# A change to a kernel

A Trainium2 kernel in raw Bass. Each change is traced through the code before it is run; then its result is given, and at the end why.

## The inputs

From the reference program:

~~~python
D_MODEL = 1024
BATCH = 1
SEQ = 256
DEPTH = 2
DEC_BATCH = 1
DEC_SEQ = 1024
PAST_LEN = 256
GRID_W = 64
HEAD_DIM = 64
A_HEADS = 8
A_KV_HEADS = 2
A_GROUP = A_HEADS // A_KV_HEADS
A_WIDTH = A_HEADS * HEAD_DIM
B_HEADS = 4
B_QK_DIM = 32
B_V_DIM = 64
B_WIDTH = B_HEADS * B_V_DIM
C_HEADS = 4
C_DK = 32
C_DV = 64
C_WIDTH = C_HEADS * C_DV
GATE_RANK = 16
GLA_TAU = 16.0
CHUNK = 64
D_MIX = A_WIDTH + B_WIDTH + C_WIDTH
Q_BLOCK = 128
ROPE_THETA = 10000.0
EPS = 1e-6
IN_SIZES = (A_WIDTH, A_KV_HEADS * HEAD_DIM, A_KV_HEADS * HEAD_DIM,
            B_HEADS * 2 * B_QK_DIM, B_HEADS * 2 * B_QK_DIM, B_WIDTH,
            C_HEADS * C_DK, C_HEADS * C_DK, C_WIDTH, 2 * GATE_RANK, D_MIX)
IN_WIDTH = sum(IN_SIZES)
kernel_name = 'hybrid_diffusion_parallel_heads_step'
~~~

The reference program's inputs, by name, type and shape:

~~~text
x_prompt: float32 [1, 256, 1024]
x_sample: float32 [1, 1024, 1024]
c: float32 [1, 1024]
cache_a_k: float32 [1, 2, 2, 256, 64]
cache_a_v: float32 [1, 2, 2, 256, 64]
cache_b_k: float32 [1, 2, 4, 256, 64]
cache_b_v: float32 [1, 2, 4, 256, 64]
state_c_fwd: float32 [1, 2, 4, 32, 64]
state_c_bwd: float32 [1, 2, 4, 32, 64]
c_ctx: float32 [1024]
w_mod: float32 [2, 1024, 3072]
b_mod: float32 [2, 3072]
g_pre: float32 [2, 1024]
g_post: float32 [2, 1024]
w_in: float32 [2, 1024, 3104]
w_out: float32 [2, 1024, 1024]
a_q_gain: float32 [2, 64]
a_k_gain: float32 [2, 64]
b_lambda_q1: float32 [2, 32]
b_lambda_k1: float32 [2, 32]
b_lambda_q2: float32 [2, 32]
b_lambda_k2: float32 [2, 32]
b_out_gain: float32 [2, 64]
c_gate_w_fwd: float32 [2, 16, 128]
c_gate_b_fwd: float32 [2, 128]
c_gate_w_bwd: float32 [2, 16, 128]
c_gate_b_bwd: float32 [2, 128]
c_out_gain: float32 [2, 64]
~~~

## The kernel

This version passes the check below. Parts that the changes do not touch are left out, as marked.

~~~python
from contextlib import ExitStack
import concourse.bass as bass
from concourse import mybir
F32 = mybir.dt.float32
F32R = mybir.dt.float32r
ACT = mybir.ActivationFunctionType
ALU = mybir.AluOpType
AX_X = mybir.AxisListType.X
P = 128
D_MODEL = 1024
DEPTH = 2
SEQ, DEC_SEQ, PAST = 256, 1024, 256
# ... lines 13 to 15 left out
B_HEADS, B_QK, B_V = 4, 32, 64
C_HEADS, C_DK, C_DV = 4, 32, 64
RANK, TAU = 16, 16.0
EPS = 1e-6
ROPE_THETA = 10000.0
KD = D_MODEL // P
TS = DEC_SEQ // P
TP = SEQ // P
T = TS + TP
TOK = T * P
NB = 512
# ... lines 27 to 34 left out
RING = 12
STAGES = 4
def tile_rows(t):
    return slice(t * P, (t + 1) * P)
# ... lines 39 to 45 left out
class ProjectionFront:
    def __init__(self, nc, ctx, l, io, per, s):
        self.l, self.io, self.per, self.s = l, io, per, s
        self.stage = ctx.enter_context(nc.sbuf_tensor("w_stage", [P, STAGES, NB], F32))
        self.xs = ctx.enter_context(nc.sbuf_tensor("x_tiles", [P, 2, D_MODEL], F32))
        self.xn = ctx.enter_context(nc.sbuf_tensor("x_normed", [P, D_MODEL], F32))
        self.ss = ctx.enter_context(nc.sbuf_tensor("x_stats", [P, 3, T], F32))
        self.tp = [ctx.enter_context(nc.psum_tensor(f"h_tr{i}", [P, KD, P], F32)) for i in range(2)]
# ... lines 54 to 63 left out
    def load_w(self, sp, first, end):
        s = self.s
        for n in range(first, min(end, KD * len(BLOCKS))):
# ... lines 67 to 72 left out
    def square(self, act, t):
        s, ss = self.s, self.ss
        act.wait_ge(s[f"p_x{t % 2}"], 16 * (t // 2 + 1))
        if t:
            act.wait_ge(s["p_turned"], t)
        act.activation(self.xn[:, :], self.xs[:, t % 2, :], ACT.Square, accum_out=ss[:, 0, t:t + 1]).then_inc(s["p_sq"], 1)
        act.wait_ge(s["p_sq"], t + 1)
        act.activation(ss[:, 1, t:t + 1], ss[:, 0, t:t + 1], ACT.Sqrt, bias=self.per["eps"][:, :],
                       scale=1.0 / D_MODEL).then_inc(s["p_std"], 1)
    def norm_x(self, dve, t):
        s, ss = self.s, self.ss
        dve.wait_ge(s["p_std"], t + 1)
        dve.reciprocal(ss[:, 2, t:t + 1], ss[:, 1, t:t + 1]).then_inc(s["p_rstd"], 1)
        dve.wait_ge(s["p_rstd"], t + 1)
        dve.tensor_scalar(self.xn[:, :], self.xs[:, t % 2, :], ss[:, 2, t:t + 1], None, ALU.mult).then_inc(s["p_xn"], 1)
    def turn(self, pe, t):
        s = self.s
        pe.wait_ge(s["p_xn"], t + 1)
        if t >= 2:
            pe.wait_ge(s["p_h32"], t - 1)
        for k in range(KD):
            mm = pe.transpose(self.tp[t % 2][:, k, :], self.xn[:, k * P:(k + 1) * P], self.per["ident"][:, :])
# ... lines 95 to 109 stand in the diff
        lams = sb("mod_lams", [P, 4, B_QK])
        prod = sb("mod_prod", [P, 2, B_QK])
        dots = sb("mod_dots", [P, 2])
        lam_c = sb("mod_lam_c", [P, 2])
        mod = sb("mod_cols", [P, 2, NT])
        one_scale = sb("mod_one_scale", [P, 2, KD])
        bcols = sb("mod_bcols", [P, NT + 2 * KD])
        acc = [ctx.enter_context(nc.psum_tensor(f"mod_acc{i}", [P, NB], F32)) for i in range(2)]
        tr = ctx.enter_context(nc.psum_tensor("mod_tr", [P, NB], F32))
        col = ctx.enter_context(nc.psum_tensor("mod_col", [P, NT, 4], F32))
        block = ctx.enter_context(nc.Block())
        def layer(ap):
            return ap[bass.ds(l, 1)]
        @block.sync
        def _(sp):
            def load_w(i):
                c, k0 = i // 2, (i % 2) * KH
                if i >= WST:
                    sp.wait_ge(s["m_lo"], i - WST + 1)
                src = io["w_mod"][bass.ds(l, 1), k0 * P:(k0 + KH) * P, c * NB:(c + 1) * NB]
                sp.dma_start(wst[:, i % WST, :, :], src.rearrange("a (k p) n -> p (a k) n", p=P)).then_inc(s[f"m_w{i % WST}"], 16)
            for i in range(WST):
                load_w(i)
            sp.dma_start(rows[0:NT, :], layer(io["b_mod"]).rearrange("a (m p) -> (a m) p", p=P)).then_inc(s["m_small"], 16)
            sp.dma_start(rows[NT:NT + KD, :], layer(io["g_pre"]).rearrange("a (m p) -> (a m) p", p=P)).then_inc(s["m_small"], 16)
            sp.dma_start(rows[NT + KD:, :], layer(io["g_post"]).rearrange("a (m p) -> (a m) p", p=P)).then_inc(s["m_small"], 16)
            for i, name in enumerate(("b_lambda_q1", "b_lambda_k1", "b_lambda_q2", "b_lambda_k2")):
                sp.dma_start(lams[:, i, :], layer(io[name]).broadcast_to([P, B_QK])).then_inc(s["m_small"], 16)
            for i, name in enumerate(("a_q_gain", "a_k_gain", "b_out_gain", "c_out_gain")):
                sp.dma_start(per["gains"][:, i, :], layer(io[name]).broadcast_to([P, HEAD_DIM])).then_inc(s["m_small"], 16)
            sp.dma_start(lam_c[:, :], layer(io["lam_consts"]).broadcast_to([P, 2])).then_inc(s["m_small"], 16)
            C = C_HEADS * C_DK
            gw = per["gate_w"]
            sp.dma_start(gw[0:RANK, 0:C], layer(io["c_gate_w_fwd"]).rearrange("a r c -> (a r) c")).then_inc(s["m_small"], 16)
            sp.dma_start(gw[RANK:2 * RANK, C:2 * C], layer(io["c_gate_w_bwd"]).rearrange("a r c -> (a r) c")).then_inc(s["m_small"], 16)
            sp.dma_start(gw[2 * RANK:2 * RANK + 1, 0:C], layer(io["c_gate_b_fwd"])).then_inc(s["m_small"], 16)
            sp.dma_start(gw[2 * RANK:2 * RANK + 1, C:2 * C], layer(io["c_gate_b_bwd"])).then_inc(s["m_small"], 16)
            for i in range(WST, 2 * CH):
                load_w(i)
            f.load_x(sp, 0)
            f.load_x(sp, 1)
            f.load_w(sp, 0, STAGES)
        @block.tensor
        def _(pe):
            def turn(c):
                pe.wait_ge(s["m_evac"], c + 1)
                for m in range(MB):
                    mm = pe.transpose(col[:, c * MB + m, :], parts[:, c, m * P:(m + 1) * P], per["ident"][0:4, 0:4])
                mm.then_inc(s["m_turned"], 1)
            pe.wait_ge(s["m_cond"], 2)
            for i in range(2 * CH):
                c = i // 2
                pe.wait_ge(s["m_lo"], i + 1)
                if i % 2 == 0 and c >= 2:
# ... lines 164 to 198 stand in the diff
            do = Chain(dve, s["m_dve"])
# ... lines 200 to 228 stand in the diff
            return ctx.enter_context(nc.sbuf_tensor(name, shape, dt))
        h_hi = sb("h_hi", [P, KD, TOK], F32R)
        h_lo = sb("h_lo", [P, KD, TOK], F32R)
        w_hi = sb("w_hi", [P, RING, NB], F32R)
        w_lo = sb("w_lo", [P, RING, NB], F32R)
        stage, tp = f.stage, f.tp
        h32 = sb("h32", [P, KD, P])
        zt = sb("z_raw", [P, 3, NB])
# ... lines 237 to 239 left out
        zp = [ctx.enter_context(nc.psum_tensor(f"z_acc{i}", [P, NB], F32)) for i in range(4)]
        block = ctx.enter_context(nc.Block())
        Zs, Us = io["Zs"], io["Us"]
        NW = KD * len(BLOCKS)
        def group(t):
            return 0 if t < TS else 1
        uses = []
        for b, (kind, _, _) in enumerate(BLOCKS):
# ... lines 248 to 253 left out
        first_use = {b: min(i for i, u in enumerate(uses) if u[0] == b) for b in range(len(BLOCKS))}
        last_use = {b: max(i for i, u in enumerate(uses) if u[0] == b) for b in range(len(BLOCKS))}
        U_USE0 = first_use[len(BLOCKS) - 2]
        def new_stores(slot, i):
            return sum(2 for j in range(slot, i, 3) if j % T >= TS and BLOCKS[j // T][1] > 0)
        def tok_block(tb):
            return slice(tb * NB, min((tb + 1) * NB, TOK))
# ... lines 261 to 267 left out
        def _(sp):
            def store_z(b, t):
# ... lines 270 to 272 left out
                sp.dma_start(Zs[tile_rows(t), c0:c0 + NB], zo[:, i % 3, :]).then_inc(s[f"p_out{i % 3}"], 16)
                if t >= TS:
                    rows = slice((t - TS) * P, (t - TS + 1) * P)
# ... lines 276 to 281 left out
            def store_u(b, t):
# ... lines 283 to 286 left out
                sp.dma_start(Us[tile_rows(t), c0:c0 + NB], zo[:, i % 3, :]).then_inc(s[f"p_out{i % 3}"], 16)
# ... lines 288 to 307 left out
        def _(pe):
            def product(i, acc, lhs, rhs, b, w_first):
# ... lines 310 to 312 left out
                for k in range(KD):
# ... lines 314 to 317 left out
                    parts = ((h_hi, w_hi), (h_hi, w_lo), (h_lo, w_hi))
                    for q, (hh, ww) in enumerate(parts):
                        w_ap, h_ap = ww[:, slot, rhs if not w_first else lhs], hh[:, k, lhs if not w_first else rhs]
                        mm = pe.matmul(acc, w_ap if w_first else h_ap, h_ap if w_first else w_ap,
                                       start=(k == 0 and q == 0), stop=(k == KD - 1 and q == 2))
                        if last and q == 2 and k < KD - 1:
                            mm.then_inc(s["p_wfree"], 1)
                if last:
                    mm.then_inc(s["p_acc"], 1)
                else:
                    mm.then_inc(s["p_acc"], 1)
            f.turn(pe, 1)
            for i, (b, what, j) in enumerate(uses):
                acc = zp[i % 4]
# ... lines 332 to 344 left out
        def _(act):
            def hi_h(t):
                act.wait_ge(s["p_h32"], t + 1)
                act.copy(h_hi[:, :, tile_rows(t)], h32[:, :, :]).then_inc(s["p_hhi"], 1)
            def hi_w(n):
# ... lines 350 to 353 left out
                act.copy(w_hi[:, n % RING, 0:cols], stage[:, n % STAGES, 0:cols]).then_inc(s["p_whi"], 1)
            def evacuate(i):
                b, what, j = uses[i]
                act.wait_ge(s["p_acc"], i + 1)
                acc = zp[i % 4]
                if what == "z":
# ... lines 360 to 366 left out
                    act.copy(zt[:, i % 3, :], acc[:, :]).then_inc(s["p_ev"], 1)
                elif what == "u":
                    q = Z_BLOCKS * T + i - U_USE0
                    act.wait_ge(s[f"p_out{q % 3}"], 16 * len(range(q % 3, q, 3)))
                    act.activation(zo[:, q % 3, :], acc[:, :], ACT.Silu).then_inc(s["p_ev"], 1)
                elif what == "cv":
                    act.copy(per["cv"][:, j, :], acc[:, 0:2 * P]).then_inc(s["p_ev"], 1)
                else:
                    tb = tok_block(j)
                    rows = 2 * RANK if what == "lr" else P
                    dst = per["lrT"] if what == "lr" else per["cqT"] if what == "cT0" else per["ckT"]
                    act.copy(dst[0:rows, tb], acc[0:rows, 0:tb.stop - tb.start]).then_inc(s["p_ev"], 1)
# ... lines 379 to 409 left out
        def _(pool):
            for n in range(NW):
                cols = BLOCKS[n // KD][2]
                pool.wait_ge(s["p_whi"], n + 1)
                pool.tensor_tensor(w_lo[:, n % RING, 0:cols], stage[:, n % STAGES, 0:cols],
                                   w_hi[:, n % RING, 0:cols].bitcast(F32), ALU.subtract).then_inc(s["p_wlo"], 1)
        @block.vector
        def _(dve):
# ... lines 418 to 424 left out
                    ins = dve.tensor_scalar(h32[:, k, :], tp[t % 2][:, k, :], per["h_scale"][:, g, k:k + 1],
                                            per["h_shift"][:, g, k:k + 1], ALU.mult, ALU.add)
                ins.then_inc(s["p_h32"], 1)
            def lo_h(t):
                dve.wait_ge(s["p_hhi"], t + 1)
                dve.tensor_tensor(h_lo[:, :, tile_rows(t)], h32[:, :, :], h_hi[:, :, tile_rows(t)].bitcast(F32),
                                  ALU.subtract).then_inc(s["p_h"], 1)
# ... lines 432 to 447 left out
            def head_sums(i):
# ... lines 449 to 454 left out
                dve.tensor_reduce(hst[:, i % 2, 0, 0:heads], heads_view(tm[:, 0, 0:w], heads), AX_X,
                                  ALU.add).then_inc(s["p_hss"], 1)
# ... lines 457 to 508 left out
CHUNK = 64
NC_S, NC_P = DEC_SEQ // CHUNK, SEQ // CHUNK
S_SLOTS = NC_S + 1 + NC_P + 1
def gla_block(nc, l, io, per, mid, att, s):
    CD, CV = C_HEADS * C_DK, C_HEADS * C_DV
    with ExitStack() as ctx:
        def sb(name, shape, dt=F32):
            return ctx.enter_context(nc.sbuf_tensor(name, shape, dt))
        def ps(name):
            return ctx.enter_context(nc.psum_tensor(name, [P, NB], F32))
        oa2 = mid["oa"][:, :, :].rearrange("p t c -> p (t c)").rearrange("p (x t c) -> p x t c", x=2, t=T)
        ob2 = mid["ob"][:, :, :, :].rearrange("p a t c -> p (a t c)").rearrange("p (x t c) -> p x t c", x=2, t=T)
        gate, soft = oa2[:, 0, :, :], oa2[:, 1, :, :]
# ... lines 522 to 530 left out
        post = sb("post_by_row", [2 * KD, P])
# ... lines 532 to 537 left out
        def slot0(t):
            return 0 if t < TS else NC_S + 1
        def step_of(d, t, c):
            n = 2 * (t if t < TS else t - TS) + c
            chunks = NC_S if t < TS else NC_P
            return n if d == 0 else chunks - 1 - n
        backward = list(range(TS - 1, -1, -1)) + list(range(T - 1, TS - 1, -1))
        @block.sync
        def _(sp):
# ... lines 547 to 549 left out
            for d, name in enumerate(("state_c_fwd", "state_c_bwd")):
# ... lines 551 to 554 left out
            sp.dma_start(io["Gs"].rearrange("g (k p) -> (g k) p", p=P), post[:, :]).then_inc(s["g_stored"], 16)
# ... lines 556 to 559 left out
            for d, name in enumerate(("new_state_c_fwd", "new_state_c_bwd")):
# ... lines 561 to 565 left out
        def _(pe):
            pe.transpose(tr_ps[0:2 * KD, 0:P], per["post"][:, :, :].rearrange("p g k -> p (g k)"), per["ident"][:, :]).then_inc(s["g_postT"], 1)
            for i in range(T // 2):
                if i >= 2:
                    pe.wait_ge(s["g_min"], i - 1)
                for t in (2 * i, 2 * i + 1):
                    mm = pe.matmul(cum_ps[i % 2][:, (t % 2) * 2 * CD:(t % 2 + 1) * 2 * CD], per["lrT"][:, tile_rows(t)],
                                   per["gate_w"][:, :], start=True, stop=True)
# ... lines 574 to 579 stand in the diff
                    mm = pe.matmul(cum_ps[t % 2][:, d * P:(d + 1) * P], gate[:, t, d * CD:(d + 1) * CD], per["tri"][:, d, :],
                                   start=True, stop=True)
                mm.then_inc(s["g_cum"], 1)
            running_sums(0)
            running_sums(1)
            for t in range(T):
                b = t % 2
                pe.wait_ge(s["g_mul"], t + 1)
# ... lines 588 to 591 left out
                for d in range(2):
                    mm = pe.transpose(tr_ps[:, d * P:(d + 1) * P], kt[:, b, 1, d, :], per["ident"][:, :])
                mm.then_inc(s["g_tr"], 1)
# ... lines 595 to 606 left out
                for c in range(2):
                    rows = slice(c * CHUNK, (c + 1) * CHUNK)
                    for d in range(2):
                        mm = pe.matmul(ds_ps[c][:, d * CV:(d + 1) * CV], k2t[rows, b, d, :], per["cv"][rows, t, :],
                                       start=True, stop=True)
                mm.then_inc(s["g_ds"], 1)
# ... lines 613 to 615 left out
                for h in range(C_HEADS):
                    cols = slice(h * C_DV, (h + 1) * C_DV)
                    for d in range(2):
                        mm = pe.matmul(o_ps[:, cols], am[:, b, d, h, :], per["cv"][:, t, cols], start=(d == 0), stop=(d == 1))
                mm.then_inc(s["g_o"], 1)
            for n, t in enumerate(backward):
# ... lines 622 to 626 left out
                for c in range(2):
                    for d in range(2):
                        mm = pe.matmul(cum_ps[n % 2][c * CHUNK:(c + 1) * CHUNK, 0:CV], qt[:, t, d, c * CHUNK:(c + 1) * CHUNK],
                                       st[:, d, slot0(t) + step_of(d, t, c), :], start=(d == 0), stop=(d == 1))
                mm.then_inc(s["g_inter"], 1)
        @block.gpsimd
        def _(pool):
            def blockdiag(t):
# ... lines 635 to 638 left out
                for d in range(2):
                    ins = pool.tensor_tensor(qbd[:, b, d, :, :], qt[:, t, d, :].unsqueeze(1).broadcast_to([P, C_HEADS, P]),
                                             per["bdmask"][:, :].unsqueeze(2).broadcast_to([P, C_HEADS, P]), ALU.mult)
# ... lines 642 to 647 left out
        @block.scalar
        def _(act):
            do = Chain(act, s["g_act"])
            act.wait_ge(s["g_postT"], 1)
            act.copy(post[:, :], tr_ps[0:2 * KD, 0:P]).then_inc(s["g_post"], 1)
            for i in range(T // 2):
                act.wait_ge(s["g_pre"], i + 1)
                act.activation(soft[:, 2 * i:2 * i + 2, :], cum_ps[i % 2][:, :].rearrange("p (t c) -> p t c", t=2),
# ... lines 656 to 662 stand in the diff
                if t >= 2:
                    act.wait_ge(s["g_mul"], t - 1)
                cum = cum_ps[b][:, 0:2 * P].rearrange("p (d i) -> p d i", d=2)
                act.activation(ex[:, b, 0, :, :], cum, ACT.Exp, scale=1.0 / TAU)
                act.activation(ex[:, b, 1, :, :], cum, ACT.Exp, scale=-1.0 / TAU)
                do(act.mul(lc[:, b, 0, :], cum[:, 0, CHUNK - 1::CHUNK], 1.0 / TAU))
                do(act.mul(lc[:, b, 1, :], cum[:, 1, 0::CHUNK], 1.0 / TAU))
                act.activation(el[:, t, :, :], lc[:, b, :, :], ACT.Exp)
                for d in range(2):
                    for c in range(2):
                        cols = slice(c * CHUNK, (c + 1) * CHUNK)
                        ins = act.activation(ex[:, b, 2, d, cols], cum[:, d, cols], ACT.Exp, scale=-1.0 / TAU,
                                             bias=lc[:, b, d, c:c + 1])
                ins.then_inc(s["g_exp"], 1)
            exps(0)
            for t in range(T):
# ... lines 679 to 684 left out
                act.copy(k2t[:, b, :, :], tr_ps[:, 0:2 * P].rearrange("p (d f) -> p d f", d=2)).then_inc(s["g_k2t"], 1)
                act.wait_ge(s["g_o"], t + 1)
                act.copy(oi[:, t, :], o_ps[:, 0:CV]).then_inc(s["g_oi"], 1)
        @block.vector
        def _(dve):
# ... lines 690 to 692 left out
            for ap, value in ((kst["B"][:, :, ones0:ones1].bitcast(F32), 1.0), (kst["B"][:, :, ones1:].bitcast(F32), 0.0),
                              (qst["B"][:, :, ones0:].bitcast(F32), 0.0), (qst2[:, :, HEAD_DIM:].bitcast(F32), 0.0),
                              (v["A"][:, :, HEAD_DIM:], 1.0), (v["B"][:, :, HEAD_DIM:], 1.0)):
                dve.memset(ap, value).then_inc(s["a_ones"], 1)
            dve.memset(st[:, :, 0, :], 0.0).then_inc(s["g_zero"], 1)
            dve.memset(st[:, :, NC_S + 1, :], 0.0).then_inc(s["g_zero"], 1)
            for i in range(T // 2):
                dve.wait_ge(s["g_abs"], i + 1)
# ... lines 701 to 708 stand in the diff
                b = t % 2
                dve.wait_ge(s["g_exp"], t + 1)
                if t >= 2:
                    dve.wait_ge(s["g_at"], 2 * t - 2)
                q, k = both(per["cqT"][:, tile_rows(t)]), both(per["ckT"][:, tile_rows(t)])
                dve.scalar_tensor_tensor(out=qt[:, t, :, :], in0=q, scalar=float(C_DK) ** -0.5, in1=ex[:, b, 0, :, :],
                                         op0=ALU.mult, op1=ALU.mult).then_inc(s["g_qt"], 1)
                dve.tensor_tensor(kt[:, b, 0, :, :], k, ex[:, b, 1, :, :], ALU.mult)
                dve.tensor_tensor(kt[:, b, 1, :, :], k, ex[:, b, 2, :, :], ALU.mult).then_inc(s["g_mul"], 1)
            def advance(d, t, c):
                n = slot0(t) + step_of(d, t, c)
                do(dve.scalar_tensor_tensor(out=st[:, d, n + 1, :], in0=st[:, d, n, :], scalar=el[:, t, d, c:c + 1],
                                            in1=st[:, d, n + 1, :], op0=ALU.mult, op1=ALU.add))
            scale_qk(0)
            for t in range(T):
# ... lines 724 to 726 left out
                for d in range(2):
# ... lines 728 to 730 left out
                    dve.tensor_tensor(am[:, b, d, :, :], at_ps[d][:, :].rearrange("p (h i) -> p h i", h=C_HEADS),
                                      per["tri"][:, d, :].unsqueeze(1).broadcast_to([P, C_HEADS, P]),
                                      ALU.mult).then_inc(s["g_am"], 1)
                dve.wait_ge(s["g_ds"], t + 1)
                for c in range(2):
                    for d in range(2):
                        dst = st[:, d, slot0(t) + step_of(d, t, c) + 1, :].rearrange("p (h e) -> p h e", h=C_HEADS)
                        ins = dve.tensor_tensor(dst, ds_ps[c][:, d * CV:(d + 1) * CV].rearrange("p (h e) -> p h e", h=C_HEADS),
                                                per["bdmask"][:, :].unsqueeze(2).broadcast_to([P, C_HEADS, C_DV]), ALU.mult)
# ... lines 740 to 745 left out
            def join(n):
                t = backward[n]
                dve.wait_ge(s["g_inter"], n + 1)
                dve.tensor_tensor(oc[:, t, :], cum_ps[n % 2][:, 0:CV], oi[:, t, :], ALU.add).then_inc(s["g_oc"], 1)
# ... lines 750 to 761 left out
KEYS = KT * P
ATT_STEPS = KT_S + 1
PREP = 30
PREP_AT = (3, 3, 4, 4, 4, 3, 3, 3, 3, 0, 0)
PREP_Q, PREP_MAX, PREP_LAST = 3, 6, 27
HALF = 5
QK_W = {"A": HEAD_DIM, "B": B_QK}
SPLIT_CHAIN = {"A": 4, "B": 5}
def attention_front(nc, ctx):
    def sb(name, shape, dt=F32):
        return ctx.enter_context(nc.sbuf_tensor(name, shape, dt))
# ... lines 773 to 779 left out
def load_part(sp, s, l, io, u, dst, h, what, sem):
# ... lines 781 to 789 left out
    first = 0 if what == "q" else PAST // P
    sp.dma_start(dst[:, first:, 0:w], src).then_inc(s[sem], 16)
    if what != "q":
# ... lines 793 to 796 left out
        sp.dma_start(dst[:, 0:first, 0:w], src).then_inc(s[sem], 16)
# ... lines 798 to 802 left out
def split(pool, s, per, att, u, h, chain0):
    n = [0]
    def do(ins):
        n[0] += 1
        ins.then_inc(s["a_pool"], 1)
        pool.wait_ge(s["a_pool"], chain0 + n[0])
    def copy(dst, src):
        one = per["one"][:, :].unsqueeze(2).broadcast_to(list(src.shape))
        return pool.tensor_tensor(dst, src, one, ALU.mult)
# ... lines 812 to 826 left out
def attention_block(nc, l, io, per, mid, att, s):
    A, B = "A", "B"
# ... lines 829 to 831 left out
    with ExitStack() as ctx:
        def sb(name, shape, dt=F32):
            return ctx.enter_context(nc.sbuf_tensor(name, shape, dt))
        v, kst, qst, qst2 = att["v"], att["kst"], att["qst"], att["qst2"]
        kT = {u: sb(f"kT{u}", [P, KEYS], F32R) for u in (A, B)}
        kT2 = sb("kTA2", [P, KEYS], F32R)
        qT = {u: sb(f"qT{u}", [P, TOK], F32R) for u in (A, B)}
        qT2 = {u: sb(f"qT2{u}", [P, TOK], F32R) for u in (A, B)}
        pr = sb("probs", [P, 2, DEC_SEQ])
        nmx = sb("neg_max_parts", [P, T, 3])
# ... lines 842 to 845 left out
        sc = [ctx.enter_context(nc.psum_tensor(f"scores{i}", [P, 2, NB], F32)) for i in range(2)]
# ... lines 847 to 856 left out
        def _(sp):
            su, wst = output_front(per)
# ... lines 859 to 869 left out
        def _(pool):
            nA, nB = SPLIT_CHAIN[A], SPLIT_CHAIN[B]
            with pool.Fori(0, TURNS - 1) as h:
                pool.wait_ge(s["a_work"], PREP * (unit(A, h) + 1))
                split(pool, s, per, att, A, h + 1, (h + 1) * (nA + nB))
                pool.wait_ge(s["a_work"], PREP * (unit(B, h) + 1))
                split(pool, s, per, att, B, h + 1, (h + 1) * (nA + nB) + nA)
        @block.tensor
        def _(pe):
            def prep(u, h, i):
                p = unit(u, h)
                bank = wk[i % 2]
                first_unit = isinstance(h, int) and h == 0 and u == A
                if i < 2:
                    if not first_unit:
                        pe.wait_ge(s["a_wkdve"], (PREP - PREP_MAX) * p - 1 + i)
                elif i < PREP_MAX:
                    pe.wait_ge(s["a_wkact"], PREP_MAX * p + i - 1)
                elif i < PREP_MAX + 2:
                    pe.wait_ge(s["a_wkact"], PREP_MAX * p + PREP_MAX)
                else:
                    pe.wait_ge(s["a_wkdve"], (PREP - PREP_MAX) * p + i - 1 - PREP_MAX)
                if i == 0:
                    pe.wait_ge(s[f"a_split{u}"], h + 1)
                if i == PREP_LAST:
                    pe.wait_ge(s["a_nm"], p + 1)
                if i < PREP_Q:
                    for j in range(4):
                        mm = pe.matmul(bank[:, j * P:(j + 1) * P], kst[u][:, 4 * i + j, :], per["ident_r"][:, :],
                                       start=True, stop=True)
                elif i < PREP_MAX or i >= PREP_LAST:
                    g = i - (PREP_Q if i < PREP_MAX else PREP_LAST)
                    src = qst2 if u == A and i >= PREP_LAST else qst[u]
                    for t in range(4 * g, min(4 * g + 4, T)):
                        mm = pe.matmul(bank[:, (t - 4 * g) * P:(t - 4 * g + 1) * P], src[:, t, :], per["ident_r"][:, :],
                                       start=True, stop=True)
                else:
                    m, rows = i - PREP_MAX, P if u == A else 3 * B_QK
                    if m < 2 * TS:
                        parts = [(m // 2, (m % 2) * NB, NB)]
                    else:
                        q0 = 2 * (m - 2 * TS)
                        keys0 = 2 * NB if q0 < TS else KT_S * P
                        parts = [(q0, keys0, SEQ), (q0 + 1, keys0, SEQ)]
                    for x, (t, k0, n) in enumerate(parts):
                        mm = pe.matmul(bank[:, x * SEQ:x * SEQ + n], qT[u][0:rows, tile_rows(t)], kT[u][0:rows, k0:k0 + n],
                                       start=True, stop=True)
                mm.then_inc(s["a_work"], 1)
            def scores(u, h, j):
# ... lines 919 to 921 left out
                if j == 0:
                    pe.wait_ge(s["a_wkdve"], (PREP - PREP_MAX) * (unit(u, h) + 1))
                slot = sc[(j + (0 if u == A else ATT_STEPS)) % 2]
                for c in range(2):
# ... lines 926 to 929 left out
                    if u == A:
                        pe.matmul(out, kT[u][:, keys], qT[u][:, q], start=True, stop=False)
                        mm = pe.matmul(out, kT2[:, keys], qT2[u][:, q], start=False, stop=True)
                    else:
                        mm = pe.matmul(out, kT[u][:, keys], qT2[u][:, q], start=True, stop=True)
                mm.then_inc(s["a_scores"], 1)
            def weigh(u, h, j, part):
# ... lines 937 to 948 left out
                for t, probs, key in work:
                    o = ob[:, t // HALF, (t % HALF) * (HEAD_DIM + 1):(t % HALF + 1) * (HEAD_DIM + 1)]
                    mm = pe.matmul(o, probs, v[u][:, key, :], start=(j == 0 and t % HALF == 0),
                                   stop=(j == KT_S - 1 or (j == KT_S and key == KT - 1)), skip_group_check=True)
                if part == 1:
                    mm.then_inc(s["a_pv"], 1)
            def run_unit(u, h, nxt):
                def prep_uses(first, n):
                    for i in range(first, first + n):
                        prep(*nxt, i)
# ... lines 959 to 964 left out
                for j in range(ATT_STEPS):
# ... lines 966 to 972 left out
                    elif done < PREP_LAST:
                        prep_uses(done, (n + 1) // 2)
                        weigh(u, h, j, 0)
                        prep_uses(done + (n + 1) // 2, n // 2)
                        weigh(u, h, j, 1)
                        scores_ahead(j)
                    else:
                        weigh(u, h, j, 0)
                        prep_uses(done, (n + 1) // 2)
                        weigh(u, h, j, 1)
# ... lines 983 to 989 stand in the diff
            with pe.Fori(0, TURNS - 1) as h:
                run_unit(A, h, (B, h))
                run_unit(B, h, (A, h + 1))
            run_unit(A, TURNS - 1, (B, TURNS - 1))
            run_unit(B, TURNS - 1, None)
        @block.scalar
        def _(act):
            def stand(u, h, i):
                p = unit(u, h)
                act.wait_ge(s["a_work"], PREP * p + i + 1)
                bank = wk[i % 2]
                if i < PREP_Q:
                    cols = slice(i * NB, (i + 1) * NB)
                    ins = act.copy(kT[u][:, cols], bank[:, :])
                    if u == A:
                        ins = act.copy(kT2[0:HEAD_DIM, cols], bank[0:HEAD_DIM, :])
                else:
                    cols = slice((i - PREP_Q) * NB, min((i - PREP_Q + 1) * NB, TOK))
                    ins = act.copy(qT[u][:, cols], bank[:, 0:cols.stop - cols.start])
                ins.then_inc(s["a_wkact"], 1)
            def exps(u, h, j):
# ... lines 1011 to 1015 left out
                if j < KT_S:
                    act.activation(pr[:, b, :], sc[b][:, :, :].rearrange("p c n -> p (c n)"), ACT.Exp,
                                   scale=SCALE[u]).then_inc(s["a_exp"], 1)
                else:
                    act.activation(pr[:, b, :].rearrange("p (c n) -> p c n", c=2)[:, :, 0:SEQ], sc[b][:, :, 0:SEQ], ACT.Exp,
                                   scale=SCALE[u]).then_inc(s["a_exp"], 1)
            def run_unit(u, h, nxt):
                for j in range(ATT_STEPS):
# ... lines 1024 to 1027 left out
                    if not nxt and j == ATT_STEPS // 2:
                        act.wait_ge(s["g_css"], 1)
                        act.activation(stats[:, 1, :, :], stats[:, 0, :, :], ACT.Sqrt, bias=per["eps"][:, :],
                                       scale=1.0 / C_DV).then_inc(s["g_cstd"], 1)
            for i in range(PREP_MAX):
                stand(A, 0, i)
            with act.Fori(0, TURNS - 1) as h:
                run_unit(A, h, (B, h))
                run_unit(B, h, (A, h + 1))
            run_unit(A, TURNS - 1, (B, TURNS - 1))
            run_unit(B, TURNS - 1, None)
        @block.vector
        def _(dve):
            def own(u, h, n):
# ... lines 1042 to 1048 stand in the diff
                        dst, src = nmx[:, m // 2, m % 2:m % 2 + 1], wk[i % 2][:, :]
                    else:
                        q0 = 2 * (m - 2 * TS)
                        dst = nmx[:, q0:q0 + 2, 2] if q0 < TS else nm[:, TS:T]
                        src = wk[i % 2][:, :].rearrange("p (t n) -> p t n", t=2)
                    dve.tensor_reduce(dst, src, AX_X, ALU.max, negate=True).then_inc(s["a_wkdve"], 1)
                dve.wait_ge(s["a_wkdve"], (PREP - PREP_MAX) * p + PREP_LAST - PREP_MAX)
                dve.tensor_reduce(nm[:, 0:TS], nmx[:, 0:TS, :], AX_X, ALU.min).then_inc(s["a_own"], 1)
# ... lines 1057 to 1060 left out
                dve.tensor_tensor(mc[:, :, 1], nm[:, :], mc[:, :, 0].bitcast(F32), ALU.subtract).then_inc(s["a_nm"], 1)
                for i in range(PREP_LAST, PREP):
                    cols = slice((i - PREP_LAST) * NB, min((i - PREP_LAST + 1) * NB, TOK))
                    dve.wait_ge(s["a_work"], PREP * p + i + 1)
                    dve.tensor_copy(qT2[u][:, cols], wk[i % 2][:, 0:cols.stop - cols.start]).then_inc(s["a_wkdve"], 1)
            def output(u, h):
# ... lines 1067 to 1075 left out
                r = rs[:, :, :].unsqueeze(3).broadcast_to([P, 2, HALF, HEAD_DIM])
                dve.tensor_tensor(dst, o[:, :, :, 0:HEAD_DIM], r, ALU.mult).then_inc(s["a_out"], 1)
            def gla_norm():
                do = Chain(dve, s["g_norm"])
                oc = mid["oc"]
                do(dve.tensor_tensor(csq[:, :, :], oc[:, :, :], oc[:, :, :], ALU.mult))
                dve.tensor_reduce(stats[:, 0, :, :], csq[:, :, :].rearrange("p t (h e) -> p t h e", h=C_HEADS), AX_X,
                                  ALU.add).then_inc(s["g_css"], 1)
# ... lines 1084 to 1088 left out
                do(dve.tensor_tensor(o4, o4, per["gains"][:, 3, :].unsqueeze(1).broadcast_to([P, T * C_HEADS, C_DV]), ALU.mult))
# ... lines 1090 to 1105 left out
def load_su(sp, s, io, su, t):
    sp.dma_start(su[:, t % 2, :], io["Us"][tile_rows(t), :]).then_inc(s[f"o_su{t % 2}"], 16)
# ... lines 1108 to 1110 left out
def output_block(nc, l, io, per, mid, s):
    BV = B_HEADS * B_V
    AW = A_HEADS * HEAD_DIM
    with ExitStack() as ctx:
        def sb(name, shape, dt=F32):
            return ctx.enter_context(nc.sbuf_tensor(name, shape, dt))
        w_hi = sb("wo_hi", [P, KD, D_MODEL], F32R)
        w_lo = sb("wo_lo", [P, KD, D_MODEL], F32R)
        gp = sb("post_rows", [P, 2, D_MODEL])
        su, wst = output_front(per)
# ... lines 1121 to 1128 left out
        m_hi = sb("mT_hi", [P, 2, KD, P], F32R)
        m_lo = sb("mT_lo", [P, 2, KD, P], F32R)
        tp = [ctx.enter_context(nc.psum_tensor(f"m_tr{i}", [P, KD, P], F32)) for i in range(2)]
        yp = [ctx.enter_context(nc.psum_tensor(f"y_acc{i}", [P, D_MODEL], F32)) for i in range(2)]
# ... lines 1133 to 1136 left out
        def _(sp):
# ... lines 1138 to 1161 left out
            for g in range(2):
                sp.dma_start(gp[:, g, :], io["Gs"][g:g + 1, :].broadcast_to([P, D_MODEL])).then_inc(s["o_gp"], 16)
# ... lines 1164 to 1170 left out
        def _(pe):
            def turn(t):
# ... lines 1173 to 1175 left out
                for k in range(KD):
                    mm = pe.transpose(tp[t % 2][:, k, :], mx[:, k * P:(k + 1) * P], per["ident"][:, :])
                mm.then_inc(s["o_turned"], 1)
            turn(0)
            turn(1)
            for t in range(T):
# ... lines 1182 to 1184 left out
                for c in range(2):
                    cols = slice(c * NB, (c + 1) * NB)
                    for k in range(KD):
                        if t == 0:
                            pe.wait_ge(s["o_wlo"], k + 1)
                        for q, (mm_, ww) in enumerate(((m_hi, w_hi), (m_hi, w_lo), (m_lo, w_hi))):
                            mm = pe.matmul(yp[t % 2][:, cols], mm_[:, t % 2, k, :], ww[:, k, cols],
                                           start=(k == 0 and q == 0), stop=(k == KD - 1 and q == 2))
                mm.then_inc(s["o_acc"], 1)
# ... lines 1194 to 1196 left out
        def _(act):
# ... lines 1198 to 1201 left out
            def hi(t):
                act.wait_ge(s["o_turned"], t + 1)
                if t >= 2:
                    act.wait_ge(s["o_acc"], t - 1)
                act.copy(m_hi[:, t % 2, :, :], tp[t % 2][:, :, :]).then_inc(s["o_mhi"], 1)
            def w_split(k):
                act.wait_ge(s[f"o_w{k % 4}"], 16 * (k // 4 + 1))
                act.copy(w_hi[:, k, :], wst[k % 4][:, 0:D_MODEL]).then_inc(s["o_whi"], 1)
# ... lines 1210 to 1235 left out
        def _(pool):
            for k in range(KD):
                pool.wait_ge(s["o_whi"], k + 1)
                pool.tensor_tensor(w_lo[:, k, :], wst[k % 4][:, 0:D_MODEL], w_hi[:, k, :].bitcast(F32),
                                   ALU.subtract).then_inc(s["o_wlo"], 1)
        @block.vector
        def _(dve):
            do = Chain(dve, s["o_dve"])
            def b_diff(t):
# ... lines 1245 to 1247 left out
                do(dve.scalar_tensor_tensor(out=bo[:, t % 2, :, :], in0=o[:, 1::2, t, :], scalar=per["neg_lam"][:, 0:1],
                                            in1=o[:, 0::2, t, :], op0=ALU.mult, op1=ALU.add))
                do(dve.tensor_tensor(bsq[:, :, :], bo[:, t % 2, :, :], bo[:, t % 2, :, :], ALU.mult))
                dve.tensor_reduce(bst[:, t % 2, 0, :], bsq[:, :, :], AX_X, ALU.add).then_inc(s["o_bss"], 1)
            def mix(t):
# ... lines 1253 to 1263 left out
                dve.tensor_tensor(mx[:, AW + BV:], mid["oc"][:, t, :], su[:, b, AW + BV:], ALU.mult).then_inc(s["o_mix"], 1)
            def lo(t):
                dve.wait_ge(s["o_mhi"], t + 1)
                dve.tensor_tensor(m_lo[:, t % 2, :, :], tp[t % 2][:, :, :], m_hi[:, t % 2, :, :].bitcast(F32),
                                  ALU.subtract).then_inc(s["o_mlo"], 1)
            def finish(t):
# ... lines 1270 to 1273 left out
                dve.scalar_tensor_tensor(out=yt[:, b, :], in0=yp[b][:, :], scalar=yst[:, 2, t:t + 1], in1=gp[:, g, :],
                                         op0=ALU.mult, op1=ALU.mult).then_inc(s["o_y1"], 1)
                dve.wait_ge(s["o_y1"], t + 1)
                dve.wait_ge(s[f"o_x{b}"], 16 * (t // 2 + 1))
                dve.tensor_tensor(yt[:, b, :], yt[:, b, :], xt[:, b, :], ALU.add).then_inc(s["o_y"], 1)
# ... lines 1279 to 1293 left out
def prologue_block(nc, io, per, s):
    with ExitStack() as ctx:
        crow = ctx.enter_context(nc.sbuf_tensor("cond_rows", [2 * KD, P], F32))
        tr = ctx.enter_context(nc.psum_tensor("cond_tr", [P, NB], F32))
# ... lines 1298 to 1310 left out
        def _(dve):
# ... lines 1312 to 1314 left out
            dve.memset(per["one"][:, :], 1.0).then_inc(s["c_set"], 1)
            dve.wait_ge(s["c_load"], 16 * len(loads))
            dve.tensor_copy(per["ident_r"][:, :], per["ident"][:, :]).then_inc(s["c_set"], 1)
            dve.wait_ge(s["c_set"], 5)
        @block.tensor
        def _(pe):
            pe.wait_ge(s["c_load"], 16 * len(loads))
            pe.transpose(tr[:, 0:2 * KD], crow[:, :], per["ident"][0:2 * KD, 0:2 * KD]).then_inc(s["c_tr"], 1)
# ... lines 1323 to 1339 left out
def program(nc, io):
    with ExitStack() as ctx:
        def sb(name, shape, dt=F32):
            return ctx.enter_context(nc.sbuf_tensor(name, shape, dt))
        s = {n: ctx.enter_context(nc.semaphore(n)) for n in SEMS}
        per = {
            "ident": sb("ident", [P, P]), "ident_r": sb("ident_r", [P, P], F32R), "tri": sb("tri", [P, 2, P]), "bdmask": sb("bdmask", [P, C_HEADS]),
            "cosA": sb("cosA", [P, TS, HEAD_DIM]), "sinA": sb("sinA", [P, TS, HEAD_DIM]),
            "cosB": sb("cosB", [P, TS, B_QK]), "sinB": sb("sinB", [P, TS, B_QK]),
            "cond": sb("cond", [P, KD, 2]), "eps": sb("eps", [P, 1]), "one": sb("one", [P, 1]),
            "gains": sb("gains", [P, 4, HEAD_DIM]), "neg_lam": sb("neg_lam", [P, 1]),
            "h_scale": sb("h_scale", [P, 2, KD]), "h_shift": sb("h_shift", [P, 2, KD]), "post": sb("post", [P, 2, KD]),
# ... lines 1352 to 1416 left out
~~~

## The check

Each version is built for the chip and then run in the instruction-level simulator with its race detector on. The run must end, and the outputs must be finite and agree with the reference within bounds. A version can fail by a data race, a semaphore race, a deadlock, NaN or inf, wrong values, a read of memory that it has not written, or a refusal by the build. The simulator fills memory that was never written with NaN and refuses most reads of bytes that still belong to an earlier tile.

## Change 1, to the kernel above

~~~diff
--- before.py
+++ after.py
@@ -95,15 +95,15 @@
         mm.then_inc(s["p_turned"], 1)
 def modulation_block(nc, l, io, per, f, s):
     NT = 3 * KD
-    WST, KH = 4, KD // 2
+    WST, WSP, KH = 4, 3, KD // 2
     CH = 3 * D_MODEL // NB
     MB = NB // P
     with ExitStack() as ctx:
         def sb(name, shape, dt=F32):
             return ctx.enter_context(nc.sbuf_tensor(name, shape, dt))
         wst = sb("mod_w", [P, WST, KH, NB])
-        w_hi = sb("mod_w_hi", [P, 2, KH, NB], F32R)
-        w_lo = sb("mod_w_lo", [P, 2, KH, NB], F32R)
+        w_hi = sb("mod_w_hi", [P, WSP, KH, NB], F32R)
+        w_lo = sb("mod_w_lo", [P, WSP, KH, NB], F32R)
         cond = sb("mod_cond", [P, KD, P], F32R)
         parts = sb("mod_parts", [2 * 2, CH, NB])
         rows = sb("mod_rows", [NT + 2 * KD, P])
@@ -164,35 +164,40 @@
                     pe.wait_ge(s["m_evac"], c - 1)
                 for kk in range(KH):
                     for q, w in enumerate((w_hi, w_lo)):
-                        mm = pe.matmul(acc[c % 2][:, :], cond[:, (i % 2) * KH + kk, :], w[:, i % 2, kk, :],
+                        mm = pe.matmul(acc[c % 2][:, :], cond[:, (i % 2) * KH + kk, :], w[:, i % WSP, kk, :],
                                        start=(i % 2 == 0 and kk == 0 and q == 0), stop=(i % 2 == 1 and kk == KH - 1 and q == 1))
                 mm.then_inc(s["m_used"], 1)
                 if i % 2 and c:
                     turn(c - 1)
+                if i == WST:
+                    pe.wait_ge(s["m_small"], 16 * 16)
+                    pe.transpose(tr[:, 0:NT + 2 * KD], rows[:, :], per["ident"][0:NT + 2 * KD, 0:NT + 2 * KD]).then_inc(s["m_tr"], 1)
             f.turn(pe, 0)
-            pe.wait_ge(s["m_small"], 16 * 16)
-            pe.transpose(tr[:, 0:NT + 2 * KD], rows[:, :], per["ident"][0:NT + 2 * KD, 0:NT + 2 * KD]).then_inc(s["m_tr"], 1)
             turn(CH - 1)
         @block.scalar
         def _(act):
             def hi(i):
                 act.wait_ge(s[f"m_w{i % WST}"], 16 * (i // WST + 1))
-                if i >= 2:
-                    act.wait_ge(s["m_used"], i - 1)
-                act.copy(w_hi[:, i % 2, :, :], wst[:, i % WST, :, :]).then_inc(s["m_hi"], 1)
-            hi(0)
-            hi(1)
+                if i >= WSP:
+                    act.wait_ge(s["m_used"], i - WSP + 1)
+                act.copy(w_hi[:, i % WSP, :, :], wst[:, i % WST, :, :]).then_inc(s["m_hi"], 1)
+            for i in range(WSP):
+                hi(i)
             for c in range(CH):
-                if c + 1 < CH:
-                    hi(2 * c + 2)
+                if c + 2 < CH:
+                    hi(2 * c + 3)
+                    act.wait_ge(s["m_used"], 2 * c + 2)
+                    act.copy(parts[:, c, :], acc[c % 2][0:4, :]).then_inc(s["m_evac"], 1)
+                    hi(2 * c + 4)
+                    if c == 1:
+                        act.wait_ge(s["m_dot"], 2)
+                        act.activation(dots[:, :], dots[:, :], ACT.Exp).then_inc(s["m_exp"], 1)
                 else:
-                    f.square(act, 0)
-                act.wait_ge(s["m_used"], 2 * c + 2)
-                act.copy(parts[:, c, :], acc[c % 2][0:4, :]).then_inc(s["m_evac"], 1)
-                if c + 1 < CH:
-                    hi(2 * c + 3)
-            act.wait_ge(s["m_dot"], 2)
-            act.activation(dots[:, :], dots[:, :], ACT.Exp).then_inc(s["m_exp"], 1)
+                    if c + 1 < CH:
+                        hi(2 * c + 3)
+                        f.square(act, 0)
+                    act.wait_ge(s["m_used"], 2 * c + 2)
+                    act.copy(parts[:, c, :], acc[c % 2][0:4, :]).then_inc(s["m_evac"], 1)
             f.square(act, 1)
         @block.vector
         def _(dve):
@@ -200,29 +205,38 @@
             do(dve.memset(cond[:, :, :].bitcast(F32), 0.0))
             do(dve.tensor_copy(cond[:, :, 0:2], per["cond"][:, :, :]))
             dve.tensor_tensor(cond[:, :, 2:4], per["cond"][:, :, :], cond[:, :, 0:2].bitcast(F32), ALU.subtract).then_inc(s["m_cond"], 2)
+            def both(ap, n):
+                return ap.unsqueeze(1).broadcast_to([P, 2, n])
+            def columns(m0, m1):
+                out = mod[:, :, m0:m1]
+                for g0 in (0, 2):
+                    add = both(bcols[:, m0:m1], m1 - m0) if g0 == 0 else out
+                    do(dve.tensor_tensor(out, col[:, m0:m1, g0:g0 + 2].rearrange("p m g -> p g m"), add, ALU.add))
             for i in range(2 * CH):
                 dve.wait_ge(s["m_hi"], i + 1)
-                dve.tensor_tensor(w_lo[:, i % 2, :, :], wst[:, i % WST, :, :], w_hi[:, i % 2, :, :].bitcast(F32),
+                dve.tensor_tensor(w_lo[:, i % WSP, :, :], wst[:, i % WST, :, :], w_hi[:, i % WSP, :, :].bitcast(F32),
                                   ALU.subtract).then_inc(s["m_lo"], 1)
+                if i == WST:
+                    dve.wait_ge(s["m_small"], 16 * 16)
+                    do(dve.tensor_tensor(prod[:, :, :], lams[:, 0:4:2, :], lams[:, 1:4:2, :], ALU.mult))
+                    dve.tensor_reduce(dots[:, :], prod[:, :, :], AX_X, ALU.add).then_inc(s["m_dot"], 2)
+                if i == 2 * WST:
+                    dve.wait_ge(s["m_exp"], 1)
+                    do(dve.tensor_tensor(per["neg_lam"][:, :], dots[:, 1:2], dots[:, 0:1], ALU.subtract))
+                    do(dve.tensor_tensor(per["neg_lam"][:, :], per["neg_lam"][:, :], lam_c[:, 0:1], ALU.subtract))
+                    do(dve.tensor_scalar(per["gains"][:, 2, :], per["gains"][:, 2, :], lam_c[:, 1:2], None, ALU.mult))
+                    dve.wait_ge(s["m_tr"], 1)
+                    do(dve.tensor_copy(bcols[:, :], tr[:, 0:NT + 2 * KD]))
             f.norm_x(dve, 0)
-            dve.wait_ge(s["m_small"], 16 * 16)
-            do(dve.tensor_tensor(prod[:, :, :], lams[:, 0:4:2, :], lams[:, 1:4:2, :], ALU.mult))
-            dve.tensor_reduce(dots[:, :], prod[:, :, :], AX_X, ALU.add).then_inc(s["m_dot"], 2)
-            dve.wait_ge(s["m_exp"], 1)
-            do(dve.tensor_tensor(per["neg_lam"][:, :], dots[:, 1:2], dots[:, 0:1], ALU.subtract))
-            do(dve.tensor_tensor(per["neg_lam"][:, :], per["neg_lam"][:, :], lam_c[:, 0:1], ALU.subtract))
-            do(dve.tensor_scalar(per["gains"][:, 2, :], per["gains"][:, 2, :], lam_c[:, 1:2], None, ALU.mult))
-            dve.wait_ge(s["m_tr"], 1)
-            do(dve.tensor_copy(bcols[:, :], tr[:, 0:NT + 2 * KD]))
+            dve.wait_ge(s["m_turned"], 2 * KD // MB)
+            columns(0, 2 * KD)
+            do(dve.tensor_copy(per["h_shift"][:, :, :], mod[:, :, 0:KD]))
+            do(dve.tensor_scalar(one_scale[:, :, :], mod[:, :, KD:2 * KD], 1.0, None, ALU.add))
+            do(dve.tensor_tensor(per["h_scale"][:, :, :], one_scale[:, :, :], both(bcols[:, NT:NT + KD], KD), ALU.mult))
+            f.norm_x(dve, 1)
             dve.wait_ge(s["m_turned"], CH)
-            for g in range(2):
-                do(dve.tensor_tensor(mod[:, g, :], col[:, :, g], bcols[:, 0:NT], ALU.add))
-                do(dve.tensor_tensor(mod[:, g, :], mod[:, g, :], col[:, :, 2 + g], ALU.add))
-                do(dve.tensor_copy(per["h_shift"][:, g, :], mod[:, g, 0:KD]))
-                do(dve.tensor_scalar(one_scale[:, g, :], mod[:, g, KD:2 * KD], 1.0, None, ALU.add))
-                do(dve.tensor_tensor(per["h_scale"][:, g, :], one_scale[:, g, :], bcols[:, NT:NT + KD], ALU.mult))
-                do(dve.tensor_tensor(per["post"][:, g, :], mod[:, g, 2 * KD:], bcols[:, NT + KD:], ALU.mult))
-            f.norm_x(dve, 1)
+            columns(2 * KD, NT)
+            do(dve.tensor_tensor(per["post"][:, :, :], mod[:, :, 2 * KD:], both(bcols[:, NT + KD:], KD), ALU.mult))
 def projection_block(nc, l, io, per, f, s):
     with ExitStack() as ctx:
         def sb(name, shape, dt=F32):
@@ -574,6 +588,8 @@
                 mm.then_inc(s["g_pre"], 1)
             pe.wait_ge(s["g_gate"], 1)
             def running_sums(t):
+                if t == 2:
+                    pe.wait_ge(s["g_gate"], 2)
                 if t >= 2:
                     pe.wait_ge(s["g_exp"], t - 1)
                 for d in range(2):
@@ -656,7 +672,8 @@
                                ACT.Abs).then_inc(s["g_abs"], 1)
             act.wait_ge(s["g_abs"], T // 2)
             do(act.activation(soft[:, :, :], soft[:, :, :], ACT.Exp, scale=-1.0))
-            act.activation(soft[:, :, :], soft[:, :, :], ACT.Ln, bias=per["one"][:, :]).then_inc(s["g_ln"], 1)
+            for part in (slice(0, 2), slice(2, T)):
+                act.activation(soft[:, part, :], soft[:, part, :], ACT.Ln, bias=per["one"][:, :]).then_inc(s["g_ln"], 1)
             def exps(t):
                 b = t % 2
                 act.wait_ge(s["g_cum"], t + 1)
@@ -701,8 +718,9 @@
                 dve.tensor_scalar(gate[:, 2 * i:2 * i + 2, :], cum_ps[i % 2][:, :].rearrange("p (t c) -> p t c", t=2),
                                   0.0, None, ALU.min).then_inc(s["g_min"], 1)
             dve.wait_ge(s["g_min"], T // 2)
-            dve.wait_ge(s["g_ln"], 1)
-            dve.tensor_tensor(gate[:, :, :], gate[:, :, :], soft[:, :, :], ALU.subtract).then_inc(s["g_gate"], 1)
+            for i, part in enumerate((slice(0, 2), slice(2, T))):
+                dve.wait_ge(s["g_ln"], i + 1)
+                dve.tensor_tensor(gate[:, part, :], gate[:, part, :], soft[:, part, :], ALU.subtract).then_inc(s["g_gate"], 1)
             def both(ap):
                 return ap.unsqueeze(1).broadcast_to([P, 2, P])
             def scale_qk(t):
@@ -983,7 +1001,17 @@
                         prep_uses(done + (n + 1) // 2, n // 2)
                         scores_ahead(j)
                     done += n
-            for i in range(PREP):
+            for i in range(PREP_MAX):
+                prep(A, 0, i)
+            pe.wait_ge(s["a_wkact"], PREP_MAX)
+            for t in range(TS):
+                if t >= 2:
+                    pe.wait_ge(s["a_wkdve"], 2 * (t - 1))
+                for c in range(2):
+                    mm = pe.matmul(sc[t % 2][:, c, :], qT[A][:, tile_rows(t)], kT[A][:, c * NB:(c + 1) * NB],
+                                   start=True, stop=True)
+                mm.then_inc(s["a_work"], 2)
+            for i in range(PREP_MAX + 2 * TS, PREP):
                 prep(A, 0, i)
             scores(A, 0, 0)
             scores(A, 0, 1)
@@ -1042,7 +1070,11 @@
                 return 2 * unit(u, h) + n
             def maxima(u, h):
                 p = unit(u, h)
-                for i in range(PREP_MAX, PREP_LAST):
+                first = isinstance(h, int) and h == 0 and u == A
+                for t in range(TS if first else 0):
+                    dve.wait_ge(s["a_work"], PREP_MAX + 2 * (t + 1))
+                    dve.tensor_reduce(nmx[:, t, 0:2], sc[t % 2][:, :, :], AX_X, ALU.max, negate=True).then_inc(s["a_wkdve"], 2)
+                for i in range(PREP_MAX + (2 * TS if first else 0), PREP_LAST):
                     m = i - PREP_MAX
                     dve.wait_ge(s["a_work"], PREP * p + i + 1)
                     if m < 2 * TS:
~~~

### Trace

1. Hunks in order.
 - Modulation buffers: `WSP = 3`; `w_hi` and `w_lo` go from 2 to 3 slots.
 - PE: slot `i % WSP`; the `rows` transpose into `tr` moves to `i == WST`.
 - ACT: new `hi` order; `dots` Exp moves to `c == 1`; `f.square(act, 0)` moves to `c == 4`.
 - DVE: lambda work moves to `i == 4` and `i == 8`. The `col` read is split in two by `columns`, under `m_turned` 4 and then `CH`. `norm_x(dve, 1)` moves between them.
 - GLA: Ln and gate subtraction split at tile 2; `g_ln` and `g_gate` reach 2.
 - Attention: the first unit's 16 score maxima go through `sc` rather than `wk`; `a_work` and `a_wkdve` step by 2.

2. Space and slots. One slot is 4·512·4 = 8 KiB per partition, so the growth is 16 KiB. The modulation buffers (wst 32, hi 24, lo 24, parts 12, cond 4 KiB) stay below the projection block's h and w buffers (40+40+24+24). Can slot 0 be overwritten early? `hi(3)` waits `m_used` ≥ 1, so PE has finished half-block 0. That PE step itself waited `m_lo` ≥ 1, so DVE's read of `w_hi[0]` is over too. `lo(3)` waits `m_hi` ≥ 4 and inherits both. At i = 11, `hi` waits `m_used` ≥ 9, and its predecessor in slot 2 is 8. The staging slot is released by `m_lo` ≥ i-3, unchanged. All of these closed.

3. ACT order: hi 0,1,2; c=0 gives hi 3, evacuation 0, hi 4; c=1 gives 5 and 6; c=2 gives 7 and 8; c=3 gives 9 and 10; c=4 gives hi 11, `square(0)`, evacuation 4; c=5 gives evacuation 5. Every index from 0 to 11 occurs once. Could the `m_dot` wait at c=1 close a cycle? DVE raises it after `lo(4)`, which needs `hi(4)` from c=0, and after `m_small` 256. The 16 small loads (3+4+4+1+4) are issued before `load_w(4)`. PE at i = 4 waits the same count. DVE at i = 8 waits `m_exp`, issued at c=1, and `m_tr`, issued by PE at i = 4. No cycle.

4. Tail of modulation. `f.turn(pe, 0)` needs `p_xn` 1; DVE gives that after `lo(11)` and `p_std` 1. `square(1)` needs `p_turned` 1, from that turn. `norm_x(dve, 1)` needs `p_std` 2, after evacuation 5, which needs `m_used` 12. PE's `turn(5)` needs `m_evac` 6. DVE waits none of them in a circle. `xn` is rewritten only after PE has turned it.

5. Operands of `columns`: `out` is [P,2,n], the `col` view [P,n,2] rearranged to [P,2,n], with an SBUF addend. One PSUM tensor per VectorE instruction, so the limit of the PSUM page is kept. `do` carries each written value to the next read in the printed pattern. Columns 0..15 come from turns 0..3, four each, and `2 * KD // MB` = 4 covers exactly those. The values are right.

6. What else touches `col` then? It is [P, 24, 4] fp32 = 384 bytes per partition, within one bank if not straddling. `turn(4)` writes `col[:, 16:20, :]` in PE's iteration i = 11, and `turn(5)` writes `col[:, 20:24, :]` at the end. Before, DVE waited `m_turned` ≥ `CH` before any read, so PE was finished. Now it waits only 4, met by `turn(3)` at i = 9.

7. Does another wait order them? DVE passes `lo(11)`, then `p_std` 1, which needs only `hi(11)` and hence `m_used` ≥ 9, then its own `p_xn`. None of these follows PE's iteration 11. For `turn(5)` the order is worse: PE waits `p_xn` 1, given just before the `col` read, then runs eight transposes and waits `m_evac` 6. Neither wait covers the `columns` instructions, and DVE waits nothing from `turn(5)` until `m_turned` ≥ 6. So the two PE writes and the two DVE reads of `col` are unordered. The bytes are disjoint, but the Trainium skill's PSUM page says a TensorE write and a VectorE access on one bank and quadrant collide, disjoint columns included. All four quadrants are read, while the transposes' output spans 128 partitions. The suspicion stands.

8. Likely timing: `turn(5)` comes after eight full transposes, so an actual overlap in one run is uncertain. A detector that goes by ordering and by bank would report it; one that goes by bytes would not.

9. GLA. ACT raises `g_ln` 1 after tiles 0..1 and 2 after the rest; DVE waits i+1 for the same slices. `running_sums(0)` and `(1)` read gate tiles 0 and 1 under `g_gate` ≥ 1. `t == 2` waits 2, and later calls follow in queue order. ACT's `exps(0)` needs `g_cum` 1, from the first part only. `scale_qk(0)` follows the second subtraction on DVE, which needs only ACT's second Ln, issued before `exps(0)`. No cycle.

10. Attention counts. Six preps give `a_work` 6. `a_wkact` ≥ 6 means `kT` and `qT` are complete. Tile t gives 6 + 2(t+1), the value DVE waits for; t = 7 gives 22. `sc[t % 2]` is reused after `a_wkdve` ≥ 2(t-1): t = 2 waits 2, tile 0's reduction. `prep` 22 waits 15, met at 16, and 24 waits 17. DVE's later wait, 21, equals 16 + 5. PE ends at 22 + 8 = 30. `nmx[:, t, 0:2]` is [P,2] from a [P,2,512] reduction, with full rows `P` as for A before.

11. First reuse of `sc`: `scores(A, 0, 0)` waits `a_wkdve` ≥ 24, after every reduction; `scores(A, 0, 1)` follows it on PE. `wk[0]` at prep 22 was last read by ACT, covered by `a_wkact` ≥ 6. Closed.

12. Weighing: slots, counts, GLA and attention hold. The one open place is DVE's first read of `col` while PE may write `turn(4)` or `turn(5)` into the same bank. The missing order is certain from the printed waits; whether the check counts it depends on its treating PSUM by bank. The forecast is a PSUM bank conflict in the modulation block, with a pass the alternative if accesses are compared by bytes.

Verdict before the run: it fails with a data race (chance of passing: 42 in 100).

### Result

The version failed with a data race.

~~~text
PsumBankConflict: PSUM bank conflict (core 0): PE WRITE(mod_col) and the earlier DVE READ(mod_col) both use PSUM bank 7, partitions 0-31, and nothing orders them: the earlier instruction is DVE instruction #29 and engine PE is only synchronized with DVE instructions through #26.
Prior Instruction I-524 : DVE TensorTensor wait:S[m_turned]>=4 out=[dt.float32@mod_cols_set:[[48, 128], [24, 2], [1, 16]]] in=[dt.float32@mod_col_set:[[96, 128], [1, 2], [4, 16]], dt.float32@mod_bcols_set:[[40, 128], [0, 2], [1, 16]]] op=AluOpType.add  update:S[m_dve]++1
Current Instruction I-398 :  PE Matmult wait:S[m_evac]>=5 out=[dt.float32@mod_col_set+64:[[96, 128], [1, 4]]] in=[dt.float32@ident_set:[[128, 4], [1, 4]], dt.float32@mod_parts_set+2048:[[3072, 4], [1, 128]]] start_tensor_calc=True stop_tensor_calc=True is_transpose=True tile_size=(32, 128) tile_position=(0, 0) 
~~~

## Trying a fix

Step 7 found this: DVE `I-524`, waiting only `m_turned` >= 4, reads `mod_col`; PE `I-398`, waiting `m_evac` >= 5, is `turn(4)`. PE follows DVE only through #26, the read is #29. `turn(5)` shares the fault. Early and late columns need separate banks; `tr` is free by then.

~~~diff
--- before.py
+++ after.py
@@ -117,4 +117,5 @@
         acc = [ctx.enter_context(nc.psum_tensor(f"mod_acc{i}", [P, NB], F32)) for i in range(2)]
         tr = ctx.enter_context(nc.psum_tensor("mod_tr", [P, NB], F32))
+        late = tr[:, 0:4 * NT].rearrange("p (m g) -> p m g", g=4)
         col = ctx.enter_context(nc.psum_tensor("mod_col", [P, NT, 4], F32))
         block = ctx.enter_context(nc.Block())
@@ -155,5 +156,6 @@
                 pe.wait_ge(s["m_evac"], c + 1)
                 for m in range(MB):
-                    mm = pe.transpose(col[:, c * MB + m, :], parts[:, c, m * P:(m + 1) * P], per["ident"][0:4, 0:4])
+                    dst = col if c * MB < 2 * KD else late
+                    mm = pe.transpose(dst[:, c * MB + m, :], parts[:, c, m * P:(m + 1) * P], per["ident"][0:4, 0:4])
                 mm.then_inc(s["m_turned"], 1)
             pe.wait_ge(s["m_cond"], 2)
@@ -210,7 +212,8 @@
             def columns(m0, m1):
                 out = mod[:, :, m0:m1]
+                src = col if m0 < 2 * KD else late
                 for g0 in (0, 2):
                     add = both(bcols[:, m0:m1], m1 - m0) if g0 == 0 else out
-                    do(dve.tensor_tensor(out, col[:, m0:m1, g0:g0 + 2].rearrange("p m g -> p g m"), add, ALU.add))
+                    do(dve.tensor_tensor(out, src[:, m0:m1, g0:g0 + 2].rearrange("p m g -> p g m"), add, ALU.add))
             for i in range(2 * CH):
                 dve.wait_ge(s["m_hi"], i + 1)
~~~

`turn(4)` and `turn(5)` now write columns 64 to 95 of `tr`. DVE's copy to `bcols` precedes `lo(11)`, and PE waits `m_lo` 12 before `turn(4)`; the late read waits `m_turned` 6. No bank or count is added. The remaining risks are the view's handling by the build and the GLA and attention hunks, which the stopped run may never have reached, though their printed waits close. A pass is likely. Chance of passing: 88 in 100.

The patched version passed the check.

The run confirms that `turn(4)` and `turn(5)`, moved to `tr`, no longer meet the early read without order; the version was not run on a chip. The patch cures the fault and keeps the early read; nothing of the change is given up. "need separate banks" is too strong: `m_turned` >= `CH` before the first read would also order it, at the price of the overlap. The GLA and attention hunks passed too, but not tested alone.

## Why change 1 failed

The rule that decides, from the Trainium skill's PSUM page, is order per bank and quadrant, though the bytes are disjoint. Before the change, `dve.wait_ge(s["m_turned"], CH)` stood before every read of `col`. The page says that such a collision raises `PSUM_COLLISION` and returns wrong data, so a chip can report that error and read wrong values when the accesses overlap. Whether they would overlap was not run.

The trace in hindsight. Step 7 decided it, on the bank rule and the `m_turned` count of step 6; both steps hold. Recounted: 4 turns of 4 columns give 16, `hi(11)` needs `m_used` 9, and the attention waits 15, 17 and 21 and the end value 30 hold. Step 8 left open whether the check goes by bank; the message settles that it does. The `turn(5)` write that step 7 also named is the same fault by the printed waits, though the message does not name it. The patched version has neither conflict. Step 5 rests on `Chain`, whose body is left out.

To carry over. When one wait for a whole PSUM tensor is split so that a first part is read early, check which later matmuls or transposes still write the same bank and quadrants, even at other columns, and give them another bank, other quadrants or a wait.
